# A change to a kernel

A Trainium2 kernel in raw Bass. Each change is traced through the code before it is run; then its result is given, and at the end why.

## The inputs

From the reference program:

~~~python
D_MODEL = 1024
BATCH = 1
SEQ = 256
DEPTH = 2
DN_HEADS = 8
DN_HEAD_DIM = 128
DN_WIDTH = DN_HEADS * DN_HEAD_DIM
DN_CONV = 4
DN_CHUNK = 64
SWA_Q_HEADS = 16
SWA_KV_HEADS = 2
SWA_HEAD_DIM = 64
SWA_GROUP = SWA_Q_HEADS // SWA_KV_HEADS
SWA_WIDTH = SWA_Q_HEADS * SWA_HEAD_DIM
SWA_KV_WIDTH = SWA_KV_HEADS * SWA_HEAD_DIM
WINDOW = 128
SWA_BLOCK = 128
ROPE_THETA = 500000.0
ROPE_DIM = SWA_HEAD_DIM // 4
D_FF = 2816
FFN_CONV = 3
EPS = 1e-6
IN_SIZES = (3 * DN_WIDTH, DN_WIDTH, DN_HEADS, DN_HEADS, SWA_WIDTH, SWA_KV_WIDTH, SWA_KV_WIDTH, D_MODEL, D_MODEL)
IN_TOTAL = 4 * DN_WIDTH + 2 * DN_HEADS + SWA_WIDTH + 2 * SWA_KV_WIDTH + 2 * D_MODEL
ATT_HEADS = 8
ATT_HEAD_DIM = 64
ATT_WIDTH = ATT_HEADS * ATT_HEAD_DIM
IDX_HEADS = 4
IDX_DIM = 64
TOPK_MAX = 256
Q_BLOCK = 128
M_HEADS = 4
M_HEAD_DIM = 128
M_WIDTH = M_HEADS * M_HEAD_DIM
CHUNK = 128
CONV_K = 4
ROPE_THETA_2 = 10000.0
_drawn_inputs = setup_inputs
def setup_inputs(seed=0):
    out = dict(first_inputs(seed))
    for name, value in second_inputs(seed + 1).items():
        if name != "x":
            out[name + "_2"] = value
    return out
def setup_inputs(seed=0):
    import zlib
    import numpy as np
    out = dict(_drawn_inputs(seed))
    spreads = {}
    factors = {'norm_mix': 2.865,
     'dn_norm': 3.683,
     'swa_q_norm': 8.0,
     'swa_k_norm': 8.0,
     'ffn_conv_b': 3.102,
     'ffn1_norm_2': 4.249,
     'mix_norm_2': 2.928,
     'conv_b_2': 25.696,
     'q_norm_2': 8.0,
     'k_norm_2': 8.0,
     'm_norm_2': 6.422,
     'ffn2_norm_2': 6.161}
    for name, (base, spread) in spreads.items():
        noise = np.random.default_rng([zlib.crc32(name.encode()), seed]).standard_normal(out[name].shape)
        drawn = base * np.exp(spread * noise) if base else spread * noise
        out[name] = jnp.asarray(drawn.astype(out[name].dtype))
    for name, factor in factors.items():
        out[name] = (out[name] * factor).astype(out[name].dtype)
    return out
~~~

## The kernel

This version passes the check below. Parts that the changes do not touch are left out, as marked.

~~~python
from contextlib import ExitStack
import numpy as np
import concourse.bass as bass
# ... lines 4 to 9 stand in the diff
P = 128
T = 256
D = 1024
KT = D // P
LAYERS = 2
DFF = 2816
FT = DFF // P
FP = FT // 2
EPS = 1e-6
NEG = -1e30
HD = 8
SLOT = KT * 272
# ... lines 22 to 35 stand in the diff
    c = np.zeros((P, C_ALL), np.float32)
    i, j = np.arange(P)[:, None], np.arange(P)[None, :]
# ... lines 38 to 41 left out
    for at, half in ((C_PERM1, 8), (C_PERM2, 32)):
        m = np.zeros((P, P), np.float32)
        for base in (0, 64):
            for r in range(half):
                m[base + r + half, base + r] = -1.0
# ... lines 47 to 53 stand in the diff
    inv2 = (10000.0 ** (-np.arange(32, dtype=np.float32) / np.float32(32))).astype(np.float32)
    ang = (np.arange(T, dtype=np.float32)[None, :] * inv2[np.arange(P) % 32][:, None]).astype(np.float32)
    c[:, C_COS2:C_COS2 + T] = np.cos(ang)
# ... lines 57 to 91 left out
        for kind, n in (("qkv", 12), ("z", 4), ("ga", 4), ("gb", 4), ("swq", 4), ("dno", 4), ("swo", 4), ("wo", 4)):
# ... lines 93 to 97 left out
        for kind, n in (("aq", 2), ("qi", 1), ("qk", 4), ("vm", 2), ("om", 2), ("out", 4)):
# ... lines 99 to 101 left out
def build(nc, a, out):
    chunks = schedule()
# ... lines 104 to 117 stand in the diff
            return ctx.enter_context(nc.sbuf_tensor(name, list(shape), dt))
        bank = [ctx.enter_context(nc.psum_tensor(f"bank{i}", [P, 512], F32)) for i in range(8)]
        L, B = bank[0:2], bank[2:8]
        LV = [b[:, :].rearrange("p (m t) -> p m t", m=2) for b in L]
# ... lines 122 to 127 left out
        nea = sb("nea", P, 16)
        ccol = sb("ccol", P, KT)
        modc = sb("modc", P, 48)
# ... lines 131 to 139 stand in the diff
        swq = sb("swq", P, KT, T)
        kd = sb("kd", P, 2, T)
        vtok = sb("vtok", P, 2, P)
        small = sb("small", P, 512)
        def ar(at, *shape):
            n = int(np.prod(shape))
            v = arena[:, at:at + n]
            if len(shape) == 2:
                return v.rearrange("p (a b) -> p a b", a=shape[0])
            if len(shape) == 3:
                return v.rearrange("p (a b c) -> p a b c", a=shape[0], b=shape[1])
            return v
        qkv = ar(0, 24, T)
        QM, LL, LO = ar(6144, 4, 4, P), ar(8192, 4, 4, P), ar(10240, 4, 4, P)
        Y, YT, W = ar(12288, 4, 4, P), ar(14336, 4, 4, P), ar(16384, 4, 4, P)
# ... lines 155 to 172 stand in the diff
        mAR, mMR, mT = ar(4096, 2, 4, P), ar(5120, 2, 4, P), ar(6144, 2, 4, P)
        mQD, mKX, mCA = ar(7168, 4, P), ar(7680, 4, P), ar(8192, 4, 132)
        mS, mH, mX = ar(9216, 2, 4, P), ar(10240, 2, 4, P), ar(11264, 2, 4, P)
        zf = zbuf[:, :, :].rearrange("p a b -> p (a b)")
        IX, IW, IM = zf[:, 0:384], zf[:, 384:768], zf[:, 768:1152]
        IT = zf[:, 1152:1920].rearrange("p (a b) -> p a b", a=2)
# ... lines 179 to 185 stand in the diff
        def sm2(i, heads_):
            return small[:, 16 * i:16 * i + 2 * heads_].rearrange("p (c h) -> p c h", c=2)
        def k(at, n=P):
# ... lines 189 to 194 left out
        VT = {(t_, l): (3 * l + t_ if t_ < 3 else 6 + l) for t_ in range(4) for l in range(LAYERS)}
# ... lines 196 to 199 left out
        def sem(name):
            return ctx.enter_context(nc.semaphore(name))
        inputs_landed = sem("inputs_landed")
        output_stored = sem("output_stored")
        chunk_multiplied = sem("chunk_multiplied")
# ... lines 205 to 230 left out
        scalar_order = sem("scalar_order")
# ... lines 232 to 241 stand in the diff
        d_coef = sem("d_coef")
# ... lines 243 to 253 left out
        hidden_ready = sem("hidden_ready")
# ... lines 255 to 266 left out
        final_copied = sem("final_copied")
# ... lines 268 to 273 stand in the diff
        d_exp = sem("d_exp")
# ... lines 275 to 292 left out
        w_landed = [ctx.enter_context(nc.semaphore(f"weights_landed{i}")) for i in range(NS)]
# ... lines 294 to 301 left out
        def release(key):
            kind, l, i = key
            if kind in ("s1", "s2"):
                return in_copied, INC[key]
            if kind == "qkv":
                return conv_done, 12 * l + i + 1
            if kind == "qk":
                return conv_done, 24 + 4 * l + i + 1
            if kind in ("swq", "z", "ga", "gb", "aq", "qi", "vm", "om"):
                return in_copied, INC[key]
            if kind in ("dno", "swo"):
                return merged, 8 * l + 4 * (kind == "swo") + i + 1
            if kind == "wo":
                return x_done, X0["wo", l] + 2 * i + 2
            if kind == "out":
                return x_done, X0["out", l] + i + 1
            if kind == "ua":
                return fconv_done, FP * l + i + 1
            fi = {"ul": l, "g1": 2 + 2 * l, "u1": 2 + 2 * l, "g2": 3 + 2 * l, "u2": 3 + 2 * l}[kind]
            if kind[0] == "g":
                return ffn_act, FP * fi + i + 1
            return hidden_ready, FP * fi + i + 1
        INC, n_inc = {}, 0
        for key in chunks:
# ... lines 326 to 328 left out
        by_turn = {r: key for key, r in R.items()}
        block = ctx.enter_context(nc.Block())
        def slot(q):
            return ring[q % NS]
        wname = dict(ua="w_up", ul="w_up", g1="ffn1_w_gate_2", u1="ffn1_w_up_2", g2="ffn2_w_gate_2", u2="ffn2_w_up_2",
                     ud="w_down", d1="ffn1_w_down_2", d2="ffn2_w_down_2", ada="w_ada", dno="w_dn_out", swo="w_swa_out",
                     wo="w_o", out="w_out_2")
# ... lines 336 to 340 left out
        landed = {}
        total = [0] * NS
        for q, (kind, _, _) in enumerate(chunks):
# ... lines 344 to 346 left out
        def _(sp):
            n_in = [0]
            def load(dst, src):
                sp.dma_start(dst, src).then_inc(inputs_landed, 16)
# ... lines 351 to 355 left out
            for l in range(LAYERS):
                for tile, rows in ((0, VA), (1, VB), (2, VC), (3, VD)):
                    for name, r0 in rows.items():
# ... lines 359 to 372 left out
                        load(rowst[r0:r0 + src.shape[0], VT[tile, l], :], src)
            for at, name, n in ((R_ALOG, "dn_a_log", 16), (R_DTB, "dn_dt_bias", 16), (R_SINK, "swa_sinks", 32), (R_GB, "gate_b_2", 16)):
                load(hrow[0:1, at:at + n], a[name].rearrange("(o l) n -> o (l n)", o=1))
# ... lines 376 to 383 stand in the diff
                    dst = s[:, :].rearrange("p (t n) -> p t n", t=KT)
                    for at, c0, n in (S1_COLS if kind == "s1" else S2_COLS):
                        sp.dma_start(dst[:, :, at:at + n], w[:, :, c0:c0 + n]).then_inc(w_landed[q % NS], 16)
                    continue
                if kind in ("ud", "d1", "d2"):
                    w = a[wname[kind]][l].rearrange("(t p) n -> p t n", p=P)
                    sp.dma_start(s[:, 0:2 * D].rearrange("p (t n) -> p t n", t=2), w[:, 2 * i:2 * i + 2, :]).then_inc(w_landed[q % NS], 16)
# ... lines 391 to 398 left out
                sp.dma_start(s[:, 0:2 * D].rearrange("p (t n) -> p t n", t=KT),
                             w[l].rearrange("(t p) n -> p t n", p=P)[:, :, c0:c0 + 256]).then_inc(w_landed[q % NS], 16)
            sp.wait_ge(final_copied, 4)
            sp.dma_start(out[0].rearrange("(b p) d -> p b d", p=P), xin2[:, :, :]).then_inc(output_stored, 16)
            sp.wait_ge(output_stored, 16)
        @block.tensor
        def _(pe):
            mm, tr = nc.tensor.matmul, nc.tensor.transpose
            cnt = dict(rs=0, rp=0, sc=0, pt=0, pv=0, lot=0)
            def arrive(key):
                q = Q[key]
                pe.wait_ge(w_landed[q % NS], landed[q])
# ... lines 411 to 416 stand in the diff
                for m in range(2):
                    for t in range(KT):
                        if norm is not None and m == 0:
                            pe.wait_ge(norm_ready, KT * norm + t + 1)
                        last = mm(o[:, m, :], w[:, t, m * P:(m + 1) * P], rhs[:, t, :], start=(t == 0), stop=(t == KT - 1))
                last.then_inc(chunk_multiplied, 1)
            def sum_squares(ni):
                for t in range(KT):
                    if t % 2 == 0:
                        pe.wait_ge(squares_ready, 4 * ni + t // 2 + 1)
# ... lines 427 to 433 left out
            def special(kind, l, ni):
# ... lines 435 to 438 left out
                pe.wait_ge(norm_ready, KT * ni + KT)
# ... lines 440 to 445 left out
                token_major(lambda t: w[:, t, 128:128 + n], lambda tt: B[5][:, tt * T:tt * T + n]).then_inc(chunk_multiplied, 1)
# ... lines 447 to 506 left out
                    cnt["lot"] += 1
# ... lines 508 to 528 stand in the diff
                tr(B[v // 4][:, (v % 4) * P:(v % 4) * P + n], rowst[0:n, v, :], ident[0:n, 0:n])
# ... lines 530 to 532 left out
            mm(B[2][:, T:2 * T], ones[0:1, :], posf[0:1, :], start=True, stop=True).then_inc(start_transposed, 1)
# ... lines 534 to 538 left out
            for l in range(LAYERS):
# ... lines 540 to 542 left out
                pe.wait_ge(chunk_modulated, 24 * (l + 1))
                for m in range(48):
                    last = mm(B[5][:, m:m + 1], acc[:, m * P:(m + 1) * P], ones[:, 0:1], start=True, stop=True)
# ... lines 546 to 557 stand in the diff
                            pe.wait_ge(head_factor, n - 1)
# ... lines 559 to 660 left out
                pe.wait_ge(in_copied, INC["swq", l, 3])
# ... lines 662 to 674 left out
            for l in range(LAYERS):
                ni = 4 + 3 * l
                sum_squares(ni)
                ffn("g1", "u1", "d1", l, ni, 2 + 2 * l)
                sum_squares(ni + 1)
# ... lines 680 to 692 stand in the diff
# ... lines 693 to 697 left out
                    mm(b[:, P:3 * P], swq[lo:lo + 64, 4 + hh // 2, P:T], kk, start=True, stop=True).then_inc(index_done, 1)
# ... lines 699 to 719 left out
                pe.wait_ge(in_copied, INC["vm", l, 1])
# ... lines 721 to 738 left out
                pe.wait_ge(in_copied, INC["om", l, 1])
# ... lines 740 to 751 left out
        def _(dve):
            v = nc.vector
            count = [0]
            def then(*ins):
                for i in ins:
                    i.then_inc(v_chain, 1)
# ... lines 758 to 763 stand in the diff
                w = slot(q)[:, 0:2 * D].rearrange("p (t n) -> p t n", t=KT)
                dst = acc[:, 256 * i:256 * i + 256]
                then(v.tensor_scalar(dst, w[:, 0, :], ccol[:, 0:1], None, ALU.mult))
                for t in range(1, KT):
# ... lines 768 to 770 left out
                    else:
                        ins.then_inc(chunk_modulated, 1)
            def scale(ni, cols, biased):
                dve.wait_ge(x_done, x_steps[ni][3])
# ... lines 775 to 781 stand in the diff
                    dve.wait_ge(silu_done, n - 1)
                ps = LV[R[key] % 2]
                dst = CV[:, n % 2, :].rearrange("p (m t) -> p m t", m=2)
# ... lines 785 to 819 left out
            def attention(nh, mask, sink):
# ... lines 821 to 860 left out
# ... lines 861 to 871 stand in the diff
# ... lines 872 to 874 left out
            v.tensor_copy(posf[0:1, :], posi[:, :]).then_inc(start_v, 1)
# ... lines 876 to 884 left out
            v.tensor_scalar(tb_, ta, float(1 / (2 * np.pi)), 12582912.0, ALU.mult, ALU.add).then_inc(start_v, 1)
# ... lines 886 to 890 left out
            v.scalar_tensor_tensor(out=tc_, in0=ta, scalar=-1.0, in1=ta, op0=ALU.mult, op1=ALU.max).then_inc(start_v, 1)
# ... lines 892 to 897 left out
            v.tensor_tensor(ccol[:, :], ccol[:, :], modc[:, 0:KT], ALU.mult).then_inc(start_v, 1)
            dve.wait_ge(start_v, 4)
            for l in range(LAYERS):
# ... lines 901 to 905 left out
# ... lines 906 to 923 stand in the diff
                v.scalar_tensor_tensor(out=sm(7), in0=sm(4), scalar=-1.0, in1=sm(6), op0=ALU.mult, op1=ALU.mult).then_inc(d_coef, 1)
                rope([(swq[:, 2 * j:2 * j + 2, :], vc(0, l, VA["swa_q_norm"]), 2) for j in range(4)]
                     + [(kd[:, :, :], vc(0, l, VA["swa_k_norm"]), 2)], cosr[:, :], sinr[:, :])
                dve.wait_ge(rope_added, turned[0])
                gcc, beta, nbe, kc = sm2(5, 8), sm2(4, 8), sm2(7, 8), sm(8, 8)
                f4 = lambda ap: ap.rearrange("p (a b) -> p a b", a=4)
                def exponents(g):
# ... lines 931 to 941 left out
                    v.tensor_tensor(tl, over(k(C_ML), 4), t1, ALU.subtract).then_inc(d_exponent, 1)
# ... lines 943 to 957 left out
                for s in range(LEVELS):
                    for g in range(4):
                        n = 4 * (LEVELS * l + s) + g
                        if s == 0:
                            dve.wait_ge(winv_done, n + 1)
                            then(v.tensor_tensor(Y[:, g, :, :], over(ident, 4), f4(B[g % 2][:, :]), ALU.subtract))
                            v.tensor_tensor(YT[:, g, :, :], over(ident, 4), LO[:, g, :, :], ALU.subtract).then_inc(y_updated, 1)
# ... lines 965 to 992 left out
                attention(16, K[:, C_SWA:C_SWA + 384], heads[:, R_SINK + 16 * l:R_SINK + 16 * l + 16])
# ... lines 994 to 999 stand in the diff
                    dve.wait_ge(chunk_multiplied, M[key] + 1)
                    y2 = yb[:, 2 * i:2 * i + 2, :]
                    then(v.tensor_tensor(y2, LV[R[key] % 2], gbb[:, 2 * i:2 * i + 2, :], ALU.mult))
                    v.tensor_tensor(mrg[:, 2 * i:2 * i + 2, :], mrg[:, 2 * i:2 * i + 2, :], y2, ALU.add).then_inc(merged, 1)
                for i in range(4):
                    key = ("wo", l, i)
                    dve.wait_ge(chunk_multiplied, M[key] + 1)
                    for m in range(2):
                        t = 2 * i + m
                        v.scalar_tensor_tensor(out=x[:, t, :], in0=LV[R[key] % 2][:, m, :], scalar=modc[:, 16 + t:17 + t],
                                                   in1=x[:, t, :], op0=ALU.mult, op1=ALU.add).then_inc(x_done, 1)
                scale(2 * l + 1, lambda t: scol[:, 8 + t:9 + t], True)
                vf = VT[2, l]
                for i in range(FP + 1):
                    if l == 0:
                        for m in range(2):
                            if i >= 1:
# ... lines 1017 to 1022 stand in the diff
                    fa, fb = FA[:, i % 2, :], FB[:, i % 2, :]
# ... lines 1024 to 1031 stand in the diff
                dve.wait_ge(chunk_multiplied, M["ud", l, FP - 1] + 1)
# ... lines 1033 to 1035 left out
            for l in range(LAYERS):
                ni, vd = 4 + 3 * l, VT[3, l]
# ... lines 1038 to 1040 left out
                dve.wait_ge(chunk_multiplied, M["s2", l, 0] + 1)
                gb0 = heads[:, R_GB + 8 * l:R_GB + 8 * l + 8]
                then(v.tensor_tensor(sm2(1, 4), B5v[:, :, 68:72], over(gb0[:, 0:4], 2), ALU.add),
                     v.tensor_tensor(sm2(2, 4), B5v[:, :, 72:76], over(gb0[:, 4:8], 2), ALU.add),
# ... lines 1045 to 1053 stand in the diff
                dve.wait_ge(in_copied, INC["om", l, 1])
# ... lines 1055 to 1083 left out
                v.tensor_tensor(em, sm(19, 8), sm(21, 8), ALU.subtract).then_inc(m_masked, 1)
# ... lines 1085 to 1126 left out
                attention(8, IM, None)
# ... lines 1128 to 1133 stand in the diff
                gated_ffn("g2", "u2", "d2", l, 3 + 2 * l, "ffn2")
            for u in range(4):
                dve.wait_ge(final_transposed, u + 1)
                v.tensor_copy(xin2[:, u // 2, 512 * (u % 2):512 * (u % 2) + 512], B[u][:, :]).then_inc(final_copied, 1)
        @block.scalar
        def _(act):
            a_ = nc.scalar.activation
            count = [0]
            def then(*ins):
                for i in ins:
                    i.then_inc(a_chain, 1)
                count[0] += len(ins)
                act.wait_ge(a_chain, count[0])
# ... lines 1147 to 1152 stand in the diff
                    act.wait_ge(x_done, x_steps[ni][u])
# ... lines 1154 to 1163 stand in the diff
            sums = [0]
# ... lines 1165 to 1172 left out
            def attention(nh, sink):
# ... lines 1174 to 1188 left out
                def copies():
                    for _ in range(4):
# ... lines 1191 to 1194 left out
                        a_(PT[:, n % 2, :], B[3 + n % 2][:, 0:384], ACT.Copy).then_inc(probs_copied, 1)
                        turned[0] += 1
                        if turned[0] % 2 == 0 and turned[0] >= 2:
                            pair = pairs[0]
                            act.wait_ge(head_weighed, 2 * pair + 2)
                            a_(atT[:, pair % (nh // 2), :], L[pair % 2][:, 0:T], ACT.Copy).then_inc(pair_copied, 1)
# ... lines 1201 to 1203 left out
                for lot in range(n):
                    if lot + 1 < n:
# ... lines 1206 to 1212 stand in the diff
                a_(FA[:, i % 2, :], L[R[key] % 2][:, :], ACT.Silu).then_inc(ffn_act, 1)
# ... lines 1214 to 1216 left out
            act.wait_ge(start_v, 3)
# ... lines 1218 to 1223 stand in the diff
                then(a_(vtok[:, :, :], B[5][:, :].rearrange("p (c n) -> p c n", c=2)[:, :, 0:P], ACT.Copy),
                     a_(sm2(4, 8), B[5][:, :].rearrange("p (c n) -> p c n", c=2)[:, :, 136:144], ACT.Exp, scale=-1.0),
                     a_(sm(3), sm(2), ACT.Exp))
# ... lines 1227 to 1239 stand in the diff
                        act.wait_ge(head_sum_done, n + 1)
# ... lines 1241 to 1256 left out
                for s in range(1, LEVELS):
                    for g in range(4):
# ... lines 1259 to 1262 left out
                        a_(W[:, g, :, :], B[g % 2][:, :].rearrange("p (a b) -> p a b", a=4), ACT.Copy).then_inc(w_copied, 1)
                for i in range(4):
# ... lines 1265 to 1281 stand in the diff
                then(a_(vtok[:, :, 0:64], B[5][:, :].rearrange("p (c n) -> p c n", c=2)[:, :, 0:64], ACT.Copy),
                     a_(sm(4, 8), sm(3, 8), ACT.Exp))
                a_(kd[:, :, :], LV[R["s2", l, 0] % 2], ACT.Copy).then_inc(in_copied, 1)
# ... lines 1285 to 1293 stand in the diff
                    act.wait_ge(chunk_multiplied, M[key] + 1)
                    src = LV[R[key] % 2].rearrange("p c (h e) -> p c h e", h=2)
                    then(a_(vaug[:, 0, 2 * i:2 * i + 2, 0:P], src[:, 0], ACT.Copy))
# ... lines 1297 to 1302 stand in the diff
                rope([True, True, False, True])
                act.wait_ge(m_rows, l + 1)
                then(a_(mAR[:, 0, :, :], B[3][:, :].rearrange("p (a b) -> p a b", a=4), ACT.Copy))
                a_(mAR[:, 1, :, :], B[4][:, :].rearrange("p (a b) -> p a b", a=4), ACT.Copy).then_inc(m_arc, 1)
# ... lines 1307 to 1311 left out
                a_(sm(24, 8), sm(24, 8), ACT.Exp).then_inc(m_expd, 1)
# ... lines 1313 to 1321 stand in the diff
            def rope_squares(pieces):
# ... lines 1323 to 1325 left out
            for l in range(LAYERS):
                for i in range(16):
# ... lines 1328 to 1332 left out
                    else:
                        n = 8 * l + i - 8
# ... lines 1335 to 1340 stand in the diff
                        if s == 0:
# ... lines 1342 to 1346 left out
                        g_.tensor_tensor(LO[:, g, :, :], LL[:, g, :, :], over(k(C_LV + s * P), 4), ALU.mult).then_inc(offdiag_ready, 1)
                pool.wait_ge(step_copied, 12 * l + 12)
                for i in range(4):
# ... lines 1350 to 1355 stand in the diff
    from concourse.bass_utils import run_bass_kernel_spmd
# ... lines 1357 to 1367 left out
~~~

## The check

Each version is built for the chip and then run in the instruction-level simulator with its race detector on. The run must end, and the outputs must be finite and agree with the reference within bounds. A version can fail by a data race, a semaphore race, a deadlock, NaN or inf, wrong values, a read of memory that it has not written, or a refusal by the build. The simulator fills memory that was never written with NaN and refuses most reads of bytes that still belong to an earlier tile.

## Change 1, to the kernel above

~~~diff
--- before.py
+++ after.py
@@ -4,6 +4,7 @@
 from concourse import mybir
 F32 = mybir.dt.float32
 I32 = mybir.dt.int32
+F32R = mybir.dt.float32r
 ALU = mybir.AluOpType
 ACT = mybir.ActivationFunctionType
 AXX = mybir.AxisListType.X
@@ -22,14 +23,15 @@
 NS = 3
 TOPK = T // 4
 C_IDENT, C_ONES, C_TRIU, C_BLK, C_PERM1, C_PERM2 = (i * P for i in range(6))
-C_MU, C_ML = 6 * P, 7 * P
-C_LV = 8 * P
+C_MU = 6 * P
+C_LV = 7 * P
 LEVELS = 7
 C_COS2 = C_LV + LEVELS * P
 C_SIN2 = C_COS2 + T
-C_SWA = C_SIN2 + T
-C_CAUS = C_SWA + 384
-C_COL = C_CAUS + 384
+C_CAUS = C_SIN2 + T
+C_SWA = C_CAUS + 2 * P
+C_ML = C_CAUS
+C_COL = C_SWA + 3 * P
 COL_EPS, COL_QS, COL_INV, COL_HPI, COL_ONE, COL_KS = range(6)
 C_ALL = C_COL + 8
 def shape_constants():
@@ -47,7 +49,6 @@
                 m[base + r, base + r + half] = 1.0
         c[:, at:at + P] = m
     c[:, C_MU:C_MU + P] = np.where(j >= i, 0.0, NEG)
-    c[:, C_ML:C_ML + P] = np.where(j <= i, 0.0, NEG)
     for s in range(LEVELS):
         w = 1 << s
         c[:, C_LV + s * P:C_LV + (s + 1) * P] = (i // (2 * w) == j // (2 * w)) & (i // w % 2 == 1) & (j // w % 2 == 0)
@@ -104,14 +105,20 @@
     Q = {key: q for q, key in enumerate(chunks)}
     unbanked = ("ada", "ud", "d1", "d2")
     M, M_OF, n_m, n_ada = {}, [], 0, 0
+    SI, SPLIT, WHOLE = {}, [], ("s1", "s2", "vm", "dno", "swo", "wo", "out")
     for key in chunks:
         if key[0] == "ada":
             n_ada += 1
-            M_OF.append((False, n_ada))
+            M_OF.append(("modulated", n_ada))
         else:
             M[key] = n_m
             n_m += 1
-            M_OF.append((True, n_m))
+            if key[0] in WHOLE:
+                M_OF.append(("multiplied", n_m))
+            else:
+                SI[key] = len(SPLIT)
+                SPLIT.append(key)
+                M_OF.append(("split", len(SPLIT)))
     R = {key: r for r, key in enumerate(k for k in chunks if k[0] not in unbanked)}
     with ExitStack() as ctx:
         def sb(name, *shape, dt=F32):
@@ -131,9 +138,13 @@
         scol = sb("scol", P, 16)
         cosr = sb("cosr", P, T)
         sinr = sb("sinr", P, T)
-        lnb = sb("lnb", P, T)
+        h_high = sb("h_high", P, KT, T, dt=F32R)
         rinv = sb("rinv", P, T)
-        arena = sb("arena", P, 23552)
+        ARENA = 23552
+        arena = sb("arena", P, ARENA)
+        arena_at = nc.sbuf_base - 4 * ARENA
+        def rounded(name, at, *shape):
+            return nc.alloc_sbuf_tensor_at(name, [P] + list(shape), F32R, offset=arena_at + 4 * at)
         zbuf = sb("zbuf", P, KT, T)
         gab = sb("gab", P, KT, T)
         gbb = sb("gbb", P, KT, T)
@@ -155,18 +166,22 @@
         KX, VX, QD = ar(18432, 4, 4, P), ar(20480, 4, 4, P), ar(22528, 2, 4, P)
         U, S1, WT, oT = ar(8192, 4, 4, P), ar(14336, 2, 4, P), ar(16384, 2, 4, P), ar(10240, HD, T)
         OSQ, ORV = ar(12288, 4, 512), ar(14336, 4, 512)
-        CV, EV, SV, RV = ar(12288, 2, 512), ar(13312, 2, 512), ar(14336, 2, 512), ar(15360, 2, 512)
+        CV, RV = ar(10240, 2, 512), ar(11264, 2, 512)
         T1, TU, TL = ar(16384, 2, 512), ar(17408, 2, 512), ar(18432, 2, 512)
         RSQ, RRV, rtmp = ar(16384, 5, 512), ar(19456, 5, 512), ar(12288, 512)
-        xin2 = ar(16384, 2, D)
-        acc = ar(12288, 6 * D)
+        xin2 = ar(6144, 2, D)
+        h_low = rounded("h_low", 12288, KT, T)
+        WH = [rounded(f"weights_high{i}", 14336 + 4096 * i, KT, T) for i in range(2)]
+        WL = [rounded(f"weights_low{i}", 16384 + 4096 * i, KT, T) for i in range(2)]
+        hidH, hidL = rounded("hidden_high", 0, 3, 512), rounded("hidden_low", 1536, 3, 512)
+        HT = ar(3072, 2, 512)
+        acc = ar(6144, 6 * D)
         HSQ = ar(6144, 8, 512)
-        tmp = ar(20480, KT, T)
+        tmp = ar(4096, KT, T)
         SP = ar(0, 2, 4, 384)
         PT = ar(3072, 2, 384)
         atT = ar(12288, KT, T)
-        hid = ar(0, FT, T)
-        FA, FB, FC = ar(5632, 2, 512), ar(6656, 2, 512), ar(7680, 2, 512)
+        FA, FB = ar(4096, 2, 512), ar(5120, 2, 512)
         mrg, yb = ar(0, KT, T), ar(2048, KT, T)
         qkm = ar(0, KT, T)
         vaug = ar(2048, 2, 4, 132)
@@ -179,7 +194,7 @@
         rowst = ar(0, 8, P)
         xin = ar(1024, 2, D)
         crow, hrow = ar(3072, P), ar(3200, P)
-        posf, ta, tb_, tc_ = ar(3328, T), ar(3584, T), ar(3840, T), ar(4096, T)
+        posf, ta, tb_, tc_ = (ar(22528 + 256 * i, T) for i in range(4))
         posi = sb("posi", 1, T, dt=I32)
         def sm(i, n=16):
             return small[:, 16 * i:16 * i + n]
@@ -232,10 +247,12 @@
         pool_order = sem("pool_order")
         start_v = sem("start_v")
         squares_ready = sem("squares_ready")
-        norm_unbiased = sem("norm_unbiased")
         norm_ready = sem("norm_ready")
         conv_done = sem("conv_done")
         chunk_modulated = sem("chunk_modulated")
+        chunk_split = sem("chunk_split")
+        h_scaled = sem("h_scaled")
+        hid_whole = sem("hid_whole")
         d_x = sem("d_x")
         d_glog = sem("d_glog")
         d_gcc = sem("d_gcc")
@@ -268,6 +285,9 @@
         start_a = sem("start_a")
         norm_factor = sem("norm_factor")
         silu_done = sem("silu_done")
+        chunk_rounded = sem("chunk_rounded")
+        h_rounded = sem("h_rounded")
+        hid_rounded = sem("hid_rounded")
         head_factor = sem("head_factor")
         d_e = sem("d_e")
         d_egc = sem("d_egc")
@@ -376,8 +396,13 @@
             assert n_in[0] == N_IN, n_in
             for q, (kind, l, i) in enumerate(chunks):
                 if q >= NS:
-                    by_tensor, n_used = M_OF[q - NS]
-                    sp.wait_ge(chunk_multiplied if by_tensor else chunk_modulated, n_used)
+                    use, n_used = M_OF[q - NS]
+                    if use == "multiplied":
+                        sp.wait_ge(chunk_multiplied, n_used)
+                    elif use == "split":
+                        sp.wait_ge(chunk_split, n_used)
+                    else:
+                        sp.wait_ge(chunk_modulated, n_used)
                 s = slot(q)
                 if kind in ("s1", "s2"):
                     w = a["w_in" if kind == "s1" else "w_in_2"][l].rearrange("(t p) n -> p t n", p=P)
@@ -411,6 +436,22 @@
                 if key in R and R[key] >= 2:
                     pe.wait_ge(*release(by_turn[R[key] - 2]))
                 return slot(q)[:, 0:2 * D].rearrange("p (t n) -> p t n", t=KT)
+            def linear3(key, high, low, norm=None):
+                n = SI[key]
+                wh, wl = WH[n % 2], WL[n % 2]
+                pe.wait_ge(chunk_split, n + 1)
+                if R[key] >= 2:
+                    pe.wait_ge(*release(by_turn[R[key] - 2]))
+                o = LV[R[key] % 2]
+                for m in range(2):
+                    for t in range(KT):
+                        if norm is not None and m == 0:
+                            pe.wait_ge(norm_ready, KT * norm + t + 1)
+                        a_, b_ = wh[:, t, m * P:(m + 1) * P], wl[:, t, m * P:(m + 1) * P]
+                        mm(o[:, m, :], a_, high[:, t, :], start=(t == 0), stop=False)
+                        mm(o[:, m, :], a_, low[:, t, :], start=False, stop=False)
+                        last = mm(o[:, m, :], b_, high[:, t, :], start=False, stop=(t == KT - 1))
+                last.then_inc(chunk_multiplied, 1)
             def linear(key, rhs, norm=None):
                 w = arrive(key)
                 o = LV[R[key] % 2]
@@ -508,21 +549,24 @@
             def ffn(ka, kb, kc, l, ni, fi):
                 for i in range(FP + 1):
                     if i < FP:
-                        linear((ka, l, i), h, norm=ni if i == 0 else None)
-                        linear((kb, l, i), h)
+                        linear3((ka, l, i), h_high, h_low, norm=ni if i == 0 else None)
+                        linear3((kb, l, i), h_high, h_low)
                     if i >= 1:
                         down(kc, l, i - 1, fi)
             def down(kc, l, i, fi):
-                    q = Q[kc, l, i]
-                    pe.wait_ge(w_landed[q % NS], landed[q])
-                    pe.wait_ge(hidden_ready, FP * fi + i + 1)
-                    w = slot(q)[:, 0:2 * D].rearrange("p (t n) -> p t n", t=2)
-                    for t in range(2):
-                        for m in range(KT):
-                            last = mm(B[m // 2][:, (m % 2) * T:(m % 2) * T + T], w[:, t, m * P:(m + 1) * P], hid[:, 2 * i + t, :],
-                                      start=(i == 0 and t == 0 and m % 2 == 0), stop=(i == FP - 1 and t == 1),
-                                      skip_group_check=True)
-                    last.then_inc(chunk_multiplied, 1)
+                n = SI[kc, l, i]
+                pe.wait_ge(chunk_split, n + 1)
+                pe.wait_ge(hidden_ready, FP * fi + i + 1)
+                wh, wl = (w[n % 2][:, :, :].rearrange("p a b -> p (a b)") for w in (WH, WL))
+                for t in range(2):
+                    for m in range(KT):
+                        o = B[m // 2][:, (m % 2) * T:(m % 2) * T + T]
+                        cols = slice(t * D + m * P, t * D + (m + 1) * P)
+                        high, low = hidH[:, i % 3, t * T:(t + 1) * T], hidL[:, i % 3, t * T:(t + 1) * T]
+                        mm(o, wh[:, cols], high, start=(i == 0 and t == 0 and m % 2 == 0), stop=False, skip_group_check=True)
+                        mm(o, wh[:, cols], low, start=False, stop=False, skip_group_check=True)
+                        last = mm(o, wl[:, cols], high, start=False, stop=(i == FP - 1 and t == 1), skip_group_check=True)
+                last.then_inc(chunk_multiplied, 1)
             pe.wait_ge(inputs_landed, 16 * N_IN)
             for v in range(8):
                 n = V_ROWS[v % 3] if v < 6 else V_ROWS[3]
@@ -546,12 +590,12 @@
                 last.then_inc(mod_summed, 1)
                 special("s1", l, 2 * l)
                 for i in range(12):
-                    linear(("qkv", l, i), h)
+                    linear3(("qkv", l, i), h_high, h_low)
                 for kind in ("z", "ga", "gb"):
                     for i in range(4):
-                        linear((kind, l, i), h)
-                for i in range(4):
-                    linear(("swq", l, i), h)
+                        linear3((kind, l, i), h_high, h_low)
+                for i in range(4):
+                    linear3(("swq", l, i), h_high, h_low)
                     for n in (8 * l + 2 * i, 8 * l + 2 * i + 1):
                         pe.wait_ge(head_squared, n + 1)
                         if n >= 2:
@@ -680,13 +724,13 @@
                 special("s2", l, ni + 1)
                 for kind, n in (("aq", 2), ("qi", 1), ("qk", 4)):
                     for i in range(n):
-                        linear((kind, l, i), h)
+                        linear3((kind, l, i), h_high, h_low)
                 for i in range(2):
                     w = arrive(("vm", l, i))
                     o = LV[R["vm", l, i] % 2]
                     token_major(lambda t: w[:, t, :], lambda tt: o[:, tt, :]).then_inc(chunk_multiplied, 1)
                 for i in range(2):
-                    linear(("om", l, i), h)
+                    linear3(("om", l, i), h_high, h_low)
                 rope([swq[:, 0:2, :], swq[:, 2:4, :], swq[:, 4:6, :], kd[:, :, :]], [True, True, False, True], C_PERM2)
                 pe.wait_ge(rope_added, cnt["rp"])
                 for hh in range(4):
@@ -758,6 +802,15 @@
                 count[0] += len(ins)
                 dve.wait_ge(v_chain, count[0])
             B5v = B[5][:, :].rearrange("p (c n) -> p c n", c=2)
+            made = [0]
+            def split(upto):
+                while made[0] < min(upto, len(SPLIT)):
+                    n = made[0]
+                    q = Q[SPLIT[n]]
+                    dve.wait_ge(chunk_rounded, n + 1)
+                    raw = slot(q)[:, 0:2 * D].rearrange("p (t n) -> p t n", t=KT)
+                    v.tensor_tensor(WL[n % 2][:, :, :], raw, WH[n % 2][:, :, :].bitcast(F32), ALU.subtract).then_inc(chunk_split, 1)
+                    made[0] += 1
             def modulate(l, i):
                 q = Q["ada", l, i]
                 dve.wait_ge(w_landed[q % NS], landed[q])
@@ -775,7 +828,10 @@
                 dve.wait_ge(norm_factor, ni + 1)
                 for t in range(KT):
                     v.scalar_tensor_tensor(out=(tmp if biased else h)[:, t, :], in0=x[:, t, :], scalar=cols(t), in1=rinv[:, :],
-                                               op0=ALU.mult, op1=ALU.mult).then_inc(norm_unbiased if biased else norm_ready, 1)
+                                               op0=ALU.mult, op1=ALU.mult).then_inc(h_scaled, 1)
+                for t in range(KT):
+                    dve.wait_ge(h_rounded, KT * ni + t + 1)
+                    v.tensor_tensor(h_low[:, t, :], h[:, t, :], h_high[:, t, :].bitcast(F32), ALU.subtract).then_inc(norm_ready, 1)
             def conv(key, n, taps, cols, bias):
                 dve.wait_ge(chunk_multiplied, M[key] + 1)
                 if n >= 2:
@@ -861,11 +917,20 @@
                 lots[0] += n
             def hidden(key, fi, i, act):
                 dve.wait_ge(chunk_multiplied, M[key] + 1)
-                v.tensor_tensor(hid[:, 2 * i:2 * i + 2, :], act.rearrange("p (m t) -> p m t", m=2), LV[R[key] % 2], ALU.mult).then_inc(hidden_ready, 1)
+                if i >= 2:
+                    dve.wait_ge(hidden_ready, FP * fi + i - 1)
+                v.tensor_tensor(HT[:, i % 2, :], act, L[R[key] % 2][:, :], ALU.mult).then_inc(hid_whole, 1)
+                dve.wait_ge(hid_rounded, FP * fi + i + 1)
+                v.tensor_tensor(hidL[:, i % 3, :], HT[:, i % 2, :], hidH[:, i % 3, :].bitcast(F32), ALU.subtract).then_inc(hidden_ready, 1)
             def gated_ffn(ka, kb, kc, l, fi, name):
                 for i in range(FP):
+                    split(SI[ka, l, i] + 2)
                     dve.wait_ge(ffn_act, FP * fi + i + 1)
+                    split(SI[kb, l, i] + 2)
                     hidden((kb, l, i), fi, i, FA[:, i % 2, :])
+                    if i >= 1:
+                        split(SI[kc, l, i - 1] + 2)
+                split(SI[kc, l, FP - 1] + 2)
                 dve.wait_ge(chunk_multiplied, M[kc, l, FP - 1] + 1)
                 for m in range(4):
                     xx = x[:, 2 * m:2 * m + 2, :]
@@ -906,18 +971,21 @@
                 then(v.tensor_tensor(modc[:, :], B[5][:, 0:48], vcol[:, va, 0:48], ALU.add))
                 then(v.scalar_tensor_tensor(out=scol[:, 0:8], in0=modc[:, 8:16], scalar=1.0, in1=vcol[:, va, 48:56], op0=ALU.add, op1=ALU.mult),
                      v.scalar_tensor_tensor(out=scol[:, 8:16], in0=modc[:, 32:40], scalar=1.0, in1=vcol[:, va, 56:64], op0=ALU.add, op1=ALU.mult))
+                split(SI["qkv", l, 0] + 1)
                 scale(2 * l, lambda t: scol[:, t:t + 1], True)
                 dve.wait_ge(chunk_multiplied, M["s1", l, 0] + 1)
                 then(v.tensor_tensor(sm2(1, 8), B5v[:, :, 128:136], over(heads[:, R_DTB + 8 * l:R_DTB + 8 * l + 8], 2), ALU.add))
                 v.scalar_tensor_tensor(out=sm(2), in0=sm(1), scalar=-1.0, in1=sm(1), op0=ALU.mult, op1=ALU.min).then_inc(d_x, 1)
                 vb = VT[1, l]
                 for i in range(12):
+                    split(SI["qkv", l, i] + 2)
                     conv(("qkv", l, i), 12 * l + i, 4, lambda tap, m: vcol[:, vb, 24 * tap + 2 * i + m:24 * tap + 2 * i + m + 1], None)
                 dve.wait_ge(d_e, l + 1)
                 then(v.scalar_tensor_tensor(out=sm(3), in0=sm(1), scalar=0.0, in1=sm(3), op0=ALU.max, op1=ALU.add),
                      v.tensor_scalar_add(sm(4), sm(4), 1.0))
                 v.tensor_tensor(sm2(0, 8), sm2(3, 8), over(nea[:, 8 * l:8 * l + 8], 2), ALU.mult).then_inc(d_glog, 1)
                 then(v.reciprocal(sm(4), sm(4)))
+                split(SI["swq", l, 3] + 1)
                 dve.wait_ge(decay_sums, l + 1)
                 v.tensor_copy(sm(5), B[5][:, 0:16]).then_inc(d_gcc, 1)
                 dve.wait_ge(d_egc, l + 1)
@@ -994,6 +1062,8 @@
                 for i in range(4):
                     key = ("dno", l, i)
                     dve.wait_ge(chunk_multiplied, M[key] + 1)
+                    if i == 0:
+                        split(SI["ua", l, 0] + 2)
                     v.tensor_tensor(mrg[:, 2 * i:2 * i + 2, :], LV[R[key] % 2], gab[:, 2 * i:2 * i + 2, :], ALU.mult).then_inc(merged, 1)
                 for i in range(4):
                     key = ("swo", l, i)
@@ -1017,6 +1087,7 @@
                                 modulate(1, 2 * i - 2 + m)
                     if i == FP:
                         break
+                    split(SI["ua", l, i] + 2)
                     dve.wait_ge(chunk_multiplied, M["ua", l, i] + 1)
                     if i >= 2:
                         dve.wait_ge(hidden_ready, FP * l + i - 1)
@@ -1024,8 +1095,12 @@
                     causal_taps(LV[R["ua", l, i] % 2], fb.rearrange("p (m t) -> p m t", m=2), 3,
                                 lambda tap, m: vcol[:, vf, FT * tap + 2 * i + m:FT * tap + 2 * i + m + 1],
                                 lambda m: vcol[:, vf, 66 + 2 * i + m:67 + 2 * i + m], fconv_done)
+                    split(SI["ul", l, i] + 2)
                     dve.wait_ge(ffn_act, FP * l + i + 1)
                     hidden(("ul", l, i), l, i, fa)
+                    if i >= 1:
+                        split(SI["ud", l, i - 1] + 2)
+                split(SI["ud", l, FP - 1] + 2)
                 if l == 0:
                     for m in range(2):
                         modulate(1, 2 * FP + m)
@@ -1045,9 +1120,12 @@
                      v.tensor_copy(sm2(5, 4), B5v[:, :, 64:68]),
                      v.memset(vaug[:, :, :, 128:129], 1.0))
                 v.scalar_tensor_tensor(out=sm(3, 8), in0=sm(2, 8), scalar=-1.0, in1=sm(2, 8), op0=ALU.mult, op1=ALU.min).then_inc(m_pre, 1)
-                for i in range(4):
+                split(SI["qk", l, 0] + 1)
+                for i in range(4):
+                    split(min(SI["qk", l, i], SI["om", l, 1] - 1) + 2)
                     conv(("qk", l, i), 24 + 4 * l + i, 4, lambda tap, m: vcol[:, vd, 24 + 8 * tap + 2 * i + m:25 + 8 * tap + 2 * i + m],
                          lambda m: vcol[:, vd, 56 + 2 * i + m:57 + 2 * i + m])
+                split(SI["om", l, 1] + 1)
                 dve.wait_ge(m_l, l + 1)
                 then(v.tensor_scalar(sm(6, 8), sm(2, 8), -1.0, 0.0, ALU.mult, ALU.max))
                 v.tensor_tensor(sm(0, 8), sm(6, 8), sm(4, 8), ALU.add).then_inc(m_gates, 1)
@@ -1128,6 +1206,8 @@
                 for i in range(4):
                     key = ("out", l, i)
                     dve.wait_ge(chunk_multiplied, M[key] + 1)
+                    if i == 0:
+                        split(SI["g2", l, 0] + 2)
                     xx = x[:, 2 * i:2 * i + 2, :]
                     v.tensor_tensor(xx, xx, LV[R[key] % 2], ALU.add).then_inc(x_done, 1)
                 scale(ni + 2, lambda t: vcol[:, vd, 16 + t:17 + t], False)
@@ -1147,6 +1227,16 @@
             def rsqrt(dst, src, scale, bias, name):
                 then(a_(dst, src, ACT.Ln, bias=col(COL_EPS), scale=scale))
                 a_(dst, dst, ACT.Exp, bias=bias, scale=-0.5).then_inc(name, 1)
+            made = [0]
+            def split(upto):
+                while made[0] < min(upto, len(SPLIT)):
+                    n = made[0]
+                    q = Q[SPLIT[n]]
+                    act.wait_ge(w_landed[q % NS], landed[q])
+                    if n >= 2:
+                        act.wait_ge(chunk_multiplied, M[SPLIT[n - 2]] + 1)
+                    a_(WH[n % 2][:, :, :], slot(q)[:, 0:2 * D].rearrange("p (t n) -> p t n", t=KT), ACT.Copy).then_inc(chunk_rounded, 1)
+                    made[0] += 1
             def norm(ni, shift):
                 nc.scalar.preload_act_table_set("natural_log_exp_and_others")
                 for u in range(4):
@@ -1154,10 +1244,14 @@
                     a_(tmp[:, 2 * u:2 * u + 2, :], x[:, 2 * u:2 * u + 2, :], ACT.Square).then_inc(squares_ready, 1)
                 act.wait_ge(norm_sum, ni + 1)
                 rsqrt(rinv[:, :], B[4][:, 0:T], 1.0 / D, 0.0, norm_factor)
-                if shift is not None:
-                    for t in range(KT):
-                        act.wait_ge(norm_unbiased, KT * ni + t + 1)
-                        a_(h[:, t, :], tmp[:, t, :], ACT.Identity, bias=modc[:, shift + t:shift + t + 1], scale=1.0).then_inc(norm_ready, 1)
+                for t in range(KT):
+                    act.wait_ge(h_scaled, KT * ni + t + 1)
+                    if shift is None:
+                        a_(h_high[:, t, :], h[:, t, :], ACT.Copy).then_inc(h_rounded, 1)
+                    else:
+                        bias = modc[:, shift + t:shift + t + 1]
+                        then(a_(h[:, t, :], tmp[:, t, :], ACT.Identity, bias=bias, scale=1.0))
+                        a_(h_high[:, t, :], tmp[:, t, :], ACT.Identity, bias=bias, scale=1.0).then_inc(h_rounded, 1)
             def silu_of_conv(n, dst):
                 act.wait_ge(conv_done, n + 1)
                 a_(dst, CV[:, n % 2, :].rearrange("p (m t) -> p m t", m=2), ACT.Silu).then_inc(silu_done, 1)
@@ -1206,7 +1300,16 @@
                         exps(lot + 1)
                     copies()
                 lots[0] += n
+            def round_hidden(kb, kc, l, fi, i):
+                split(SI[kb, l, i] + 2)
+                act.wait_ge(hid_whole, FP * fi + i + 1)
+                if i >= 3:
+                    act.wait_ge(chunk_multiplied, M[kc, l, i - 3] + 1)
+                a_(hidH[:, i % 3, :], HT[:, i % 2, :], ACT.Copy).then_inc(hid_rounded, 1)
+                if i >= 1:
+                    split(SI[kc, l, i - 1] + 2)
             def silu_of_gate(key, fi, i):
+                split(SI[key] + 2)
                 act.wait_ge(chunk_multiplied, M[key] + 1)
                 if i >= 2:
                     act.wait_ge(hidden_ready, FP * fi + i - 1)
@@ -1218,6 +1321,7 @@
             then(a_(sinr[:, :], ta, ACT.Sin))
             a_(cosr[:, :], tc_, ACT.Sin, bias=col(COL_HPI), scale=-1.0).then_inc(start_a, 1)
             for l in range(LAYERS):
+                split(SI["qkv", l, 0] + 1)
                 norm(2 * l, 0)
                 act.wait_ge(chunk_multiplied, M["s1", l, 0] + 1)
                 act.wait_ge(d_x, l + 1)
@@ -1227,13 +1331,16 @@
                 a_(kd[:, :, :], LV[R["s1", l, 0] % 2], ACT.Copy).then_inc(in_copied, 1)
                 a_(sm(3), sm(3), ACT.Ln, bias=col(COL_ONE), scale=1.0).then_inc(d_e, 1)
                 for i in range(12):
+                    split(SI["qkv", l, i] + 2)
                     silu_of_conv(12 * l + i, qkv[:, 2 * i:2 * i + 2, :])
                 for kind, buf, func in (("z", zbuf, ACT.Silu), ("ga", gab, ACT.Sigmoid), ("gb", gbb, ACT.Sigmoid)):
                     for i in range(4):
+                        split(SI[kind, l, i] + 2)
                         act.wait_ge(chunk_multiplied, M[kind, l, i] + 1)
                         a_(buf[:, 2 * i:2 * i + 2, :], LV[R[kind, l, i] % 2], func).then_inc(in_copied, 1)
                 nc.scalar.preload_act_table_set("natural_log_exp_and_others")
                 for i in range(4):
+                    split(min(SI["swq", l, i] + 2, SI["swq", l, 3] + 1))
                     act.wait_ge(chunk_multiplied, M["swq", l, i] + 1)
                     a_(swq[:, 2 * i:2 * i + 2, :], LV[R["swq", l, i] % 2], ACT.Copy).then_inc(in_copied, 1)
                     for n in (8 * l + 2 * i, 8 * l + 2 * i + 1):
@@ -1265,17 +1372,24 @@
                     act.wait_ge(osum_done, 4 * l + i + 1)
                     rsqrt(ORV[:, i, :], B[i % 2][:, :], 1.0 / P, 0.0, out_factor)
                 attention(16, True)
+                act.wait_ge(chunk_multiplied, M["dno", l, 0] + 1)
+                split(SI["ua", l, 0] + 2)
                 norm(2 * l + 1, 24)
                 for i in range(FP):
+                    split(SI["ua", l, i] + 2)
                     act.wait_ge(fconv_done, FP * l + i + 1)
                     if i >= 2:
                         act.wait_ge(hidden_ready, FP * l + i - 1)
                     a_(FA[:, i % 2, :], FB[:, i % 2, :], ACT.Silu).then_inc(ffn_act, 1)
+                    round_hidden("ul", "ud", l, l, i)
+                split(SI["ud", l, FP - 1] + 2)
             for l in range(LAYERS):
                 ni = 4 + 3 * l
                 norm(ni, None)
                 for i in range(FP):
                     silu_of_gate(("g1", l, i), 2 + 2 * l, i)
+                    round_hidden("u1", "d1", l, 2 + 2 * l, i)
+                split(SI["d1", l, FP - 1] + 2)
                 norm(ni + 1, None)
                 act.wait_ge(chunk_multiplied, M["s2", l, 0] + 1)
                 act.wait_ge(m_pre, l + 1)
@@ -1285,9 +1399,11 @@
                 a_(sm(4, 8), sm(4, 8), ACT.Ln, bias=col(COL_ONE), scale=1.0).then_inc(m_l, 1)
                 for kind, n, t0 in (("aq", 2, 0), ("qi", 1, 4)):
                     for i in range(n):
+                        split(SI[kind, l, i] + 2)
                         act.wait_ge(chunk_multiplied, M[kind, l, i] + 1)
                         a_(swq[:, t0 + 2 * i:t0 + 2 * i + 2, :], LV[R[kind, l, i] % 2], ACT.Copy).then_inc(in_copied, 1)
                 for i in range(4):
+                    split(SI["qk", l, i] + 2)
                     silu_of_conv(24 + 4 * l + i, qkm[:, 2 * i:2 * i + 2, :])
                 for i in range(2):
                     key = ("vm", l, i)
@@ -1297,6 +1413,7 @@
                     a_(vaug[:, 1, 2 * i:2 * i + 2, 0:P], src[:, 1], ACT.Copy).then_inc(in_copied, 1)
                 for i in range(2):
                     key = ("om", l, i)
+                    split(SI["om", l, 1] + 1)
                     act.wait_ge(chunk_multiplied, M[key] + 1)
                     a_(gab[:, 2 * i:2 * i + 2, :], LV[R[key] % 2], ACT.Sigmoid).then_inc(in_copied, 1)
                 nc.scalar.preload_act_table_set("natural_log_exp_and_others")
@@ -1313,9 +1430,13 @@
                 act.wait_ge(m_w, l + 1)
                 rsqrt(sm(27, 8), sm(27, 8), 1.0 / P, 0.0, m_factor)
                 attention(8, False)
+                act.wait_ge(chunk_multiplied, M["out", l, 0] + 1)
+                split(SI["g2", l, 0] + 2)
                 norm(ni + 2, None)
                 for i in range(FP):
                     silu_of_gate(("g2", l, i), 3 + 2 * l, i)
+                    round_hidden("u2", "d2", l, 3 + 2 * l, i)
+                split(SI["d2", l, FP - 1] + 2)
         @block.gpsimd
         def _(pool):
             g_ = nc.gpsimd
@@ -1335,6 +1456,7 @@
                         pool.wait_ge(head_factor, n + 1)
                         qq = qkv[:, 2 * i - 16:2 * i - 14, :]
                         g_.tensor_tensor(qq, qq, RV[:, n % 2, :].rearrange("p (m t) -> p m t", m=2), ALU.mult).then_inc(head_normed, 1)
+                pool.wait_ge(chunk_multiplied, M["swq", l, 3] + 1)
                 rope_squares([(j, swq[:, 2 * j:2 * j + 2, :], INC["swq", l, j]) for j in range(4)] + [(4, kd[:, :, :], INC["s1", l, 0])])
                 for s in range(LEVELS):
                     for g in range(4):
@@ -1350,6 +1472,7 @@
                     o = oT[:, 2 * i:2 * i + 2, :]
                     g_.tensor_tensor(OSQ[:, i, :].rearrange("p (m t) -> p m t", m=2), o, o, ALU.mult).then_inc(out_squared, 1)
             for l in range(LAYERS):
+                pool.wait_ge(chunk_multiplied, M["om", l, 1] + 1)
                 rope_squares([(0, swq[:, 0:2, :], INC["aq", l, 0]), (1, swq[:, 2:4, :], INC["aq", l, 1]), (3, kd[:, :, :], INC["s2", l, 0])])
 def kernel(**inputs):
     import concourse.bacc as bacc
~~~

### Trace

1. Diff in order, without judgement.
- F32R is added. Constants are repacked: C_CAUS, then C_SWA at +2P, C_ML = C_CAUS.
- M_OF gains kinds; SI/SPLIT number the non-ada chunks outside WHOLE.
- lnb is replaced by h_high. F32R aliases are placed in the arena: h_low, WH, WL, hidH, hidL. CV, RV, xin2, acc, tmp, FA, FB and posf.. move; HT is new.
- norm_unbiased is replaced by h_scaled/h_rounded. chunk_split, chunk_rounded, hid_whole and hid_rounded are new.
- SP waits by the kind of chunk q-NS.
- PE: linear3 and down use three products.
- DVE: split, scale, hidden, and split calls along the layer, among them at dno i=0 and out i=0.
- ACT: split, norm, round_hidden and their calls.
- Pool: waits on M["swq",l,3] and M["om",l,1] before rope_squares.

2. Constants. C_MU=768, C_LV=896, C_COS2=1792, C_SIN2=2048, C_CAUS=2304, C_SWA=2560, C_COL=2944. A 384-wide causal mask [tri, 0, tri] would share its last 128 columns with the window mask's first block, also tri, and its first block is the removed C_ML. The filling lines are left out; the packing is consistent.

3. Arena in floats. h_low 12288-14336, WH0 14336-16384, WL0 16384-18432, WH1 18432-20480, WL1 20480-22528, posf.. 22528-23552. hidH 0-1536, hidL 1536-3072, HT 3072-4096, FA 4096-5120, FB 5120-6144, acc 6144-12288. The layer 1 modulation runs during the layer 0 FFN and touches only acc, so it misses hidH, HT, FA and FB. CV 10240-11264 overlaps acc, but conv follows mod_summed. These fit.

4. arena_at = nc.sbuf_base - 4*ARENA is taken right after the arena is allocated, so it is the arena's start if the base rises by exactly the tensor's bytes. Growth is h_high 8192 B less lnb 1024 B less 256 constant columns, 1024 B: 6144 B. Several sizes are left out, so the total cannot be formed.

5. First trips of split. SPLIT[0] = qkv 0. ACT waits w_landed, writes WH0 and increments chunk_rounded to 1; DVE waits 1, writes WL0 and increments chunk_split to 1; PE waits 1. At n=2 ACT waits chunk_multiplied of SPLIT[0] before rewriting WH0, and DVE's WL0 write follows chunk_rounded 3, hence also that product. SP reuses the slot after chunk_split, after both readers. The reuse is ordered.

6. Is qkv's lookahead safe in the ring of NS=3? Before conv 0, split(SI+2) needs qkv 0 and qkv 1; their slots come free from chunks three earlier, each used without conv 0. For conv i, chunk i+1 loads after chunk i-2 is split, which DVE has already done. ACT issues the same split before each silu. No cycle here.

7. Norm. For t=0..7 DVE writes tmp or h and increments h_scaled; ACT rounds to h_high and increments h_rounded; DVE writes h_low and increments norm_ready. In the biased branch ACT's `then` waits for its h write before the h_high write carrying the increment, so DVE's read of h is covered. PE waits on norm_ready for each t, or in `special` once for the whole norm. Closed.

8. Hidden. At i=3 hidH slot 0 is rewritten after ACT waits for down(0); hidL follows hid_rounded. HT slot i%2 is rewritten after hidden_ready for i-2. Closed for i=0, 3 and 10.

9. DVE's new call at the deltanet output:
`dve.wait_ge(chunk_multiplied, M[key] + 1)`, `if i == 0: split(SI["ua", l, 0] + 2)`, and only then `v.tensor_tensor(mrg[...] ...).then_inc(merged, 1)`.
Can the split finish before the first merged increment? It demands ua 0 and ul 0. DVE waits chunk_rounded of ua 0, and ACT raises it only after `act.wait_ge(w_landed[q % NS], landed[q])` for ua 0.

10. Where does ua 0 stand in the ring? The schedule's visible tuple ends ("dno",4), ("swo",4), ("wo",4). The lines adding ua are left out, but M numbers chunks in list order and is compared with chunk_multiplied, raised in PE issue order; the Trainium skill (TensorE page) says matmuls start and complete in program order. The first FFN product reads the normalised x that exists only after wo's x_done, so ua 0 comes after wo 3. With wo 3 directly in front, q(ua 0)-3 is wo 1; any ada chunk between would put q-3 later, not earlier. wo is in WHOLE, so SP waits chunk_multiplied at M["wo",l,1]+1 or later before it issues the load.

11. Can PE reach wo 1 meanwhile? dno 0 and dno 1 use the two L banks. dno 2 has R two above dno 0, and arrive waits `release(by_turn[R[key] - 2])`, which for dno 0 is (merged, 8*l+1). At l=0 that is merged >= 1. merged is incremented only by DVE, after the split of step 9; the printed increments of merged are the dno and swo lines alone. merged stays 0.

12. The cycle at l=0: DVE waits chunk_rounded for ua 0; ACT waits w_landed for ua 0; SP waits chunk_multiplied for wo 1; PE waits merged >= 1 at dno 2; merged is owed by DVE. Could DVE have made ua 0 earlier, so that the loop in split does nothing? The previous DVE call is `split(SI["swq", l, 3] + 1)`, ending exactly at swq 3, and ua 0 is the next SPLIT entry. The while loop therefore runs, and nothing breaks the cycle.

13. The out site has the same form. g2 0 needs out 1, which can run; u2 0 needs out 2 multiplied, and out 2 needs x_done from out 0, issued after the split. A second cycle, reached later.

14. Pool waits. swq 3 is multiplied without needing RSQ, so RSQ (16384-18944) over WL0/WH1 is safe; om 1 likewise precedes the second rope_squares. These hold.

15. Weighing: the early buffer reuse is ordered, and no printed line gives an earlier race. The unseen space total and the F32R placement remain small risks. The cycle in step 12 occurs on every schedule, in layer 0, before any FFN work. The forecast is that the run stops there with DVE, ACT, SP and PE all waiting.

Verdict before the run: it deadlocks (chance of passing: 6 in 100).

### Result

The version deadlocked.

~~~text
DeadlockException: Deadlock detected!
simulate(): machine quiescent with 64 timeline(s) still parked — deadlock:
  core 0 I-18694: parked on SemWait { wait: SyncWait { sync_type: semaphore, id: 171, ant_name: Some("chunk_rounded"), wait_mode: sem_ge_imm, wait_value: Some(29), wait_reg: None }, receive_overhead_ns: 7 }
  core 0 I-22206: parked on SemWait { wait: SyncWait { sync_type: semaphore, id: 198, ant_name: Some("weights_landed2"), wait_mode: sem_ge_imm, wait_value: Some(352), wait_reg: None }, receive_overhead_ns: 4 }
  core 0 I-224: parked on SemWait { wait: SyncWait { sync_type: semaphore, id: 102, ant_name: Some("chunk_multiplied"), wait_mode: sem_ge_imm, wait_value: Some(32), wait_reg: None }, receive_overhead_ns: 0 }
[cut]
~~~

## Trying a fix

Steps 9 to 13 found it. `chunk_rounded` 29 is DVE's wait for ua 0 after 28 splits, `weights_landed2` 352 ACT's; SP stops earlier than step 11 said, at `chunk_multiplied` 32, dno 2. Splits must follow the dno, swo, wo and out releases; likely the trailing ud split must follow `modulate`.

~~~diff
--- before.py
+++ after.py
@@ -1063,6 +1063,4 @@
                     key = ("dno", l, i)
                     dve.wait_ge(chunk_multiplied, M[key] + 1)
-                    if i == 0:
-                        split(SI["ua", l, 0] + 2)
                     v.tensor_tensor(mrg[:, 2 * i:2 * i + 2, :], LV[R[key] % 2], gab[:, 2 * i:2 * i + 2, :], ALU.mult).then_inc(merged, 1)
                 for i in range(4):
@@ -1079,4 +1077,5 @@
                         v.scalar_tensor_tensor(out=x[:, t, :], in0=LV[R[key] % 2][:, m, :], scalar=modc[:, 16 + t:17 + t],
                                                    in1=x[:, t, :], op0=ALU.mult, op1=ALU.add).then_inc(x_done, 1)
+                split(SI["ua", l, 0] + 2)
                 scale(2 * l + 1, lambda t: scol[:, 8 + t:9 + t], True)
                 vf = VT[2, l]
@@ -1101,8 +1100,8 @@
                     if i >= 1:
                         split(SI["ud", l, i - 1] + 2)
-                split(SI["ud", l, FP - 1] + 2)
                 if l == 0:
                     for m in range(2):
                         modulate(1, 2 * FP + m)
+                split(SI["ud", l, FP - 1] + 2)
                 dve.wait_ge(chunk_multiplied, M["ud", l, FP - 1] + 1)
                 for t in range(KT):
@@ -1207,8 +1206,7 @@
                     key = ("out", l, i)
                     dve.wait_ge(chunk_multiplied, M[key] + 1)
-                    if i == 0:
-                        split(SI["g2", l, 0] + 2)
                     xx = x[:, 2 * i:2 * i + 2, :]
                     v.tensor_tensor(xx, xx, LV[R[key] % 2], ALU.add).then_inc(x_done, 1)
+                split(SI["g2", l, 0] + 2)
                 scale(ni + 2, lambda t: vcol[:, vd, 16 + t:17 + t], False)
                 gated_ffn("g2", "u2", "d2", l, 3 + 2 * l, "ffn2")
~~~

With every merged and x_done increment issued before DVE waits, PE can finish wo and out, SP can load the next pair, and ACT can round it before its norm. At the end of the layer 0 FFN, modulating ada 22 and 23 first frees their slots for s1 and qkv 0 of layer 1. No arena range or count changes. The interleaving of ada chunks is left out, so a later cycle, or a race in code not yet reached, remains the main risk. Chance of passing: 72 in 100.

The patched version deadlocked.

~~~text
DeadlockException: Deadlock detected!
simulate(): machine quiescent with 29 timeline(s) still parked — deadlock:
  core 0 I-18827: parked on SemWait { wait: SyncWait { sync_type: semaphore, id: 171, ant_name: Some("chunk_rounded"), wait_mode: sem_ge_imm, wait_value: Some(34), wait_reg: None }, receive_overhead_ns: 7 }
  core 0 I-18829: parked on DeviceAcquire { device: Engine { engine: DVE, component: WAIT_STAGE }, role: OTHER, parts: DeviceParts { mask: 65535, mode: 0 } }
  core 0 I-18831: parked on DeviceAcquire { device: Engine { engine: DVE, component: WAIT_STAGE }, role: OTHER, parts: DeviceParts { mask: 65535, mode: 0 } }
  core 0 I-18833: parked on DeviceAcquire { device: Engine { engine: DVE, component: WAIT_STAGE }, role: OTHER, parts: DeviceParts { mask: 65535, mode: 0 } }
[cut]
~~~

### A second try, on top of the first

The first fault is gone: `chunk_rounded` passes 29 and now parks at 34. After 28 layer-0 mixer chunks come likely ua 0, ul 0, ua 1, ul 1, ud 0, ua 2, so 34 is ua 2, demanded at i=1 by `split(SI["ud", l, i - 1] + 2)`. The rest of the message is DVE's queue and a cut. SP may load ua 2 only when the chunk three earlier is used. The schedule is left out; a layer-1 ada chunk likely stands there or just ahead, numbered 2 or 3. DVE modulates those only at the head of the loop for i=2, after this wait. ACT and SP then wait in the same ring. Chunks 2i and 2i+1 must be modulated in turn i before the ud split; the last pair already precedes its split.

~~~diff
--- before.py
+++ after.py
@@ -1081,8 +1081,4 @@
                 vf = VT[2, l]
                 for i in range(FP + 1):
-                    if l == 0:
-                        for m in range(2):
-                            if i >= 1:
-                                modulate(1, 2 * i - 2 + m)
                     if i == FP:
                         break
@@ -1098,4 +1094,7 @@
                     dve.wait_ge(ffn_act, FP * l + i + 1)
                     hidden(("ul", l, i), l, i, fa)
+                    if l == 0:
+                        for m in range(2):
+                            modulate(1, 2 * i + m)
                     if i >= 1:
                         split(SI["ud", l, i - 1] + 2)
~~~

If the ring runs ua, ul, ada, ada, ud, the slots of ua and ul of the next turn are freed before DVE asks for them, and each ada load depends only on chunks already multiplied, split or modulated. Turns 0 to 10 cover ada 0 to 21, the tail 22 and 23, so the count stays 24. Writes stay in acc, clear of the FFN buffers. The unseen order of the schedule and the code beyond layer 0 remain the risk. Chance of passing: 74 in 100.

The patched version passed the check.

The passing run confirms that modulating earlier in the layer 0 FFN cures the second cycle; the ada placement was guessed from left-out lines, and the version was not run on a chip. "Splits must follow the dno, swo, wo and out releases" is too strong: after all `merged` increments, wo 0's `x_done` suffices if ul 0 stands right behind ua 0 in the left-out schedule, and out 0's suffices at out. The first try's "than step 11 said" should name step 12; step 11 says where PE stops. "Chunks 2i and 2i+1 must be modulated" before the ud split is not shown for both: in the ring that the second try assumes, ua 2 needs only ada 2. The hunks at out and the trailing ud split were not tested alone.

## Why change 1 failed

The rule comes from the code: a wait must not stand, on its engine, before an increment it depends on through the in-order loader. Before the change DVE waited only for ada weights; PE alone waited for the dno, swo, wo and FFN weights, so `merged` and `x_done` never stood behind a later load.

The second fault breaks the same rule inside the layer 0 FFN. The ring also carries the ada chunks, whose slots SP gets back only through `chunk_modulated`, raised by DVE. A split must therefore come after the modulation of every ada chunk that stands at least `NS` = 3 places before the chunk it makes. Their exact places are left out; the passing run bears this reading out.

A chip would hang too; the Trainium skill's page on debugging hangs names an unsatisfiable set of semaphore waits as a cause.

The trace in hindsight. Steps 9 to 12 decided the first deadlock. In step 12, "SP waits chunk_multiplied for wo 1" is false: wo 1 is M 38 and would need 39. SP issues in order and stops at dno 2, seven loads before the load of ua 0, the one that waits for wo 1. The cycle stands, shorter than drawn.

Step 10 rested on left-out schedule lines; the first message's counts agree with the order it assumed for ua 0. That result also shows that space and F32R placement did not stop the build. Step 13's second cycle was not run as such; the patched version does not have it, since that split now follows the out loop.

The trace followed the lookahead through qkv in step 6 but not through the layer 0 FFN, where ada chunks share the ring. The second deadlock arose there.

To carry over. When a lookahead wait on weights is added to an engine that also frees slots or banks, list what the in-order loader needs to reach that chunk, including chunks of other kinds that share the ring. Then check that none of it depends on an increment the same engine makes after the wait.
